# A change to a kernel

A Trainium2 kernel in raw Bass. Each change is traced through the code before it is run; then its result is given, and at the end why.

## The inputs

From the reference program:

~~~python
D_MODEL = 1024
BATCH = 1
SEQ = 1024
DEPTH = 2
GRID_W = 64
CTX_LEN = 256
EPS = 1e-6
F_GROUPS = 4
F_GDIM = 64
F_WIDTH = F_GROUPS * F_GDIM
NA_HEADS = 8
HEAD_DIM = 64
NA_WIDTH = NA_HEADS * HEAD_DIM
NA_WIN_R = 8
NA_WIN_C = 16
ATTN_SCALE = HEAD_DIM ** -0.5
ROPE_BASE = 10000.0
ROPE_HALF = HEAD_DIM // 2
ROPE_PER_AXIS = HEAD_DIM // 4
CONV_WIDTH = 256
CONV_K = 3
N_BRANCH = 3
COL_F = 0
COL_Q = COL_F + F_WIDTH
COL_K = COL_Q + NA_WIDTH
COL_V = COL_K + NA_WIDTH
COL_CX = COL_V + NA_WIDTH
COL_CB = COL_CX + CONV_WIDTH
COL_CC = COL_CB + CONV_WIDTH
COL_G = COL_CC + CONV_WIDTH
IN_WIDTH = COL_G + N_BRANCH * D_MODEL
N_EXPERTS = 16
N_GROUPS = 4
EXPERTS_PER_GROUP = N_EXPERTS // N_GROUPS
TOPK_GROUPS = 1
TOP_K = 2
D_EXPERT = 512
MOE_BLOCK = 128
kernel_name = 'hybrid_fourier_na_conv_grouped_moe_dit'
_drawn_inputs = setup_inputs
def setup_inputs(seed: int = 0) -> dict:
    key = jax.random.key(seed)
    ks = jax.random.split(key, 24)
    D = D_MODEL
    def nrm(k, shape, scale):
        return jax.random.normal(k, shape, jnp.float32) * scale
    return {
        'x': nrm(ks[0], (BATCH, SEQ, D), 1.0),
        'c': nrm(ks[1], (BATCH, D), 1.0),
        'ctx': nrm(ks[2], (BATCH, CTX_LEN, D), 1.0),
        'c_ctx': nrm(ks[3], (D,), 1.0),
        'ada_w': nrm(ks[4], (DEPTH, D, 6 * D), 0.5 * D ** -0.5),
        'ada_b': nrm(ks[5], (DEPTH, 6 * D), 0.02),
        'norm1_g': 1.0 + nrm(ks[6], (DEPTH, D), 0.05),
        'w_in': nrm(ks[7], (DEPTH, D, IN_WIDTH), D ** -0.5),
        'qn_g': 1.0 + nrm(ks[8], (DEPTH, HEAD_DIM), 0.05),
        'kn_g': 1.0 + nrm(ks[9], (DEPTH, HEAD_DIM), 0.05),
        'rpb': nrm(ks[10], (DEPTH, NA_HEADS, 2 * NA_WIN_R - 1, 2 * NA_WIN_C - 1), 0.2),
        'conv_w': nrm(ks[11], (DEPTH, CONV_K, CONV_WIDTH), CONV_K ** -0.5),
        'w_f': nrm(ks[12], (DEPTH, F_WIDTH, D), F_WIDTH ** -0.5),
        'w_na': nrm(ks[13], (DEPTH, NA_WIDTH, D), NA_WIDTH ** -0.5),
        'w_cv': nrm(ks[14], (DEPTH, CONV_WIDTH, D), CONV_WIDTH ** -0.5),
        'w_o': nrm(ks[15], (DEPTH, D, D), D ** -0.5),
        'norm2_g': 1.0 + nrm(ks[16], (DEPTH, D), 0.05),
        'router_w': nrm(ks[17], (D, N_EXPERTS), D ** -0.5),
        'router_b': nrm(ks[18], (N_EXPERTS,), 0.01),
        'w1': nrm(ks[19], (DEPTH, N_EXPERTS, D, D_EXPERT), D ** -0.5),
        'w3': nrm(ks[20], (DEPTH, N_EXPERTS, D, D_EXPERT), D ** -0.5),
        'w2': nrm(ks[21], (DEPTH, N_EXPERTS, D_EXPERT, D), D_EXPERT ** -0.5),
    }
def setup_inputs(seed=0):
    import zlib
    import numpy as np
    out = dict(_drawn_inputs(seed))
    spreads = {}
    factors = {'qn_g': 5.909, 'kn_g': 5.512, 'rpb': 6.499}
    for name, (base, spread) in spreads.items():
        noise = np.random.default_rng([zlib.crc32(name.encode()), seed]).standard_normal(out[name].shape)
        drawn = base * np.exp(spread * noise) if base else spread * noise
        out[name] = __import__('jax').numpy.asarray(drawn.astype(out[name].dtype))
    for name, factor in factors.items():
        out[name] = (out[name] * factor).astype(out[name].dtype)
    return out
~~~

## The kernel

This version passes the check below. Parts that the changes do not touch are left out, as marked.

~~~python
import concourse.bass as bass
from concourse import mybir
from contextlib import ExitStack
import numpy as np
F32 = mybir.dt.float32
F32R = mybir.dt.float32r
I32 = mybir.dt.int32
ALU = mybir.AluOpType
ACT = mybir.ActivationFunctionType
AX = mybir.AxisListType
P = 128
D = 1024
# ... lines 13 to 77 left out
def hybrid_backbone(nc, a, out):
    with ExitStack() as es:
# ... lines 80 to 113 left out
        names = {"stage": 0, "used": 0, "pool": 0}
        def sem(name):
            n = names["used"]
            names["used"] += 1
# ... lines 118 to 152 left out
        for n, (stage, args) in enumerate(stages):
            names.update(stage=n, used=0)
# ... lines 155 to 161 left out
PLAN_USED = 96
# ... lines 163 to 185 left out
def apart(eng, passed):
    eng.sem_inc(passed, 1)
# ... lines 188 to 249 left out
def arrive_and_project(s, layer, last):
# ... lines 251 to 325 left out
    with nc.Block() as block:
        @block.sync
        def _(sp):
# ... lines 329 to 351 left out
            else:
                used = sp.value_load(s["plan"][0:1, PLAN_USED:PLAN_USED + 1], min_val=1, max_val=48)
                sp.wait_ge(s["y_added"], used // 2 * 32 + 48)
                apart(sp, s_go)
# ... lines 356 to 770 left out
def conv_branch(s, layer, last):
# ... lines 772 to 795 left out
    s_x, s_g, s_u, s_y = sem("conv_x"), sem("conv_gate"), sem("conv_u"), sem("conv_y")
# ... lines 797 to 804 left out
    with nc.Block() as block:
# ... lines 806 to 821 left out
        def _(pe):
            turn = None
            for n, (j, (t0, tn, _)) in enumerate(work):
                if n == 0:
                    continue
                if n >= 2:
                    pe.wait_ge(s_g, n - 1)
# ... lines 829 to 851 left out
        def _(act):
            for k in range(KD):
                act.activation(whi[1][:, k], wb[:, 1, k], ACT.Copy).then_inc(s_whi, 1)
            for n, (j, (t0, tn, _)) in enumerate(work):
# ... lines 856 to 860 left out
                act.activation(YC[:, j, t0:t0 + tn], banks[3 * (n % 2) + 1][:, 0:tn], ACT.Copy).then_inc(s_g, 1)
            act.wait_ge(s_g, len(work))
        @block.vector
        def _(dve):
# ... lines 865 to 881 left out
            for n, (j, (t0, tn, off)) in enumerate(work):
# ... lines 883 to 899 left out
                for t0, tn, off in segs:
# ... lines 901 to 910 left out
                    dve.wait_ge(s_g, n + 1)
# ... lines 912 to 915 left out
def fourier_branch(s, layer, last):
# ... lines 917 to 933 left out
    with nc.Block() as block:
# ... lines 935 to 1033 left out
    to = attention_inputs(s)[2][(pair * 6 + k) % 3]
# ... lines 1035 to 1037 left out
def attention(s, layer, last):
# ... lines 1039 to 1095 left out
    with nc.Block() as block:
# ... lines 1097 to 1367 left out
def gates_and_merge(s, layer, last):
# ... lines 1369 to 1434 left out
    with nc.Block() as block:
# ... lines 1436 to 1638 left out
        def _(pool):
            def clear():
                if ada:
                    pool.wait_ge(s_rs, 32)
                pool.memset(zeros, 0.0).then_inc(s_zero, 1)
            def body(i, b, final, modulate):
                for n, (q, span) in enumerate(work):
                    if q == 0:
                        continue
                    t0, tn = spans[span]
                    c = b * 2 * NS + n - NS
                    pool.wait_ge(s_pr, i * U + (b * U + n + 4))
                    pool.wait_ge(s_mg, i * (2 * NS) + (c + 2))
                    to = MERGED[:, bass.ds(i + b, 1), t0:t0 + tn].rearrange("p o n -> p (o n)")
                    apart(pool, s_pool)
                    pool.tensor_tensor(to, to, prod[c % 2][:, 0:tn], ALU.add).then_inc(s_mg, 1)
            pool.sem_inc(s_mg, 2)
            chunks(pool, body, None, clear)
            pool.wait_ge(s_mg, 2 + KD * NS * 2)
def broadcast_columns(s, pe, columns, bank):
    for j, col in enumerate(columns):
        mm = pe.matmul(bank[:, j * P:(j + 1) * P], col.broadcast_to([P, P]), s["ident"][:], start=True, stop=True)
    return mm
def mix_and_route(s, layer, last):
    nc, sem, place, vec, mod, banks, part = (s[k] for k in ("nc", "sem", "place", "vec", "mod", "banks", "part"))
    NQ = NTX if last else NT
    NW = 1 if last else 2
    MERGED, MLO, MHI = merged_rows(s, last), part(A_R, KD, SEQ if last else TOK), part(A_H, NT, KD, P)
    at = A_R + KD * TOK
    wo = [place(A_ATT, KD, 512), place(at, KD, 512)]
    wlo = [part(A_ATT, KD, 512), part(at, KD, 512)]
    whi = [part(A_ATT + 4096, KD, 512), part(at + 4096, KD, 512)]
    g1 = place(A_ATT + 8192, 2, D)
    X, H2 = [place(i * D, D) for i in range(3)], [place((3 + i) * D, D) for i in range(3)]
    mul, add = place(6 * D, 2, D), place(8 * D, 2, D)
    HT2 = [place(A_H + t * D, KD, P) for t in range(NQ)]
    junk = [place(A_H + t * D, D) for t in range(NQ)]
    at = A_R + KD * TOK + 8192
    tmp = [place(at + i * 512, 512) for i in range(2)]
    at += D
    rw = place(at, KD, RW)
    rt = place(at + KD * RW, RT_TOTAL)
    ones = place(at + KD * RW + RT_TOTAL, P)
    at += KD * RW + RT_TOTAL + P
    tri, thr, iota = rt[:, RT_TRI:RT_TRI + P], rt[:, RT_THR:RT_THR + NT], rt[:, RT_IOTA:RT_IOTA + EXP]
    desc, start = rt[:, RT_DESC:RT_DESC + EXP], rt[:, RT_START:RT_START + EXP]
    upto, row = rt[:, RT_UPTO:RT_UPTO + EXP], rt[:, RT_ROW:RT_ROW + 1]
    fold = rt[:, RT_FOLD:RT_FOLD + EXP]
    free = [at]
    def cell(*dims):
        at, size = free[0], int(np.prod(dims))
        free[0] += (size + 7) // 8 * 8
        return place(at, *dims)
    S, M, OH = ([cell(*dims) for _ in range(2)] for dims in ((2, EXP), (2, EXP), (2, 2 * EXP)))
    MS = [cell(EXP) for _ in range(2)]
    SB, T1, T2 = cell(2, EXP), cell(2, EXP), cell(2, 2 * EXP)
    hi, both, top, mark = cell(8, 2), cell(8, 2), cell(8), cell(8)
    one, wd, fd = cell(2), cell(2, 2), cell(2, 2)
    sq, root, rstd, sqh = cell(NT), cell(NT), cell(NT), cell(4)
    nb, acc, nbr, cmp, cols, before = cell(8), cell(EXP), cell(EXP), cell(EXP), cell(8), cell(EXP)
    parts = [cell(P) for _ in range(2)]
    info, infof = s["info"], s["info"][:].bitcast(F32)
    dest, plan = s["dest"], s["plan"]
    s_w = [sem(f"w_o_loaded_{i}") for i in range(2)]
    s_xl, s_xst, s_hst = ([sem(f"{name}_{i}") for i in range(3)] for name in ("x_loaded", "x_stored", "h2_stored"))
    s_ld, s_init = sem("constants_loaded"), sem("slots_emptied")
    s_whi, s_wlo, s_mhi, s_mlo = sem("weights_hi"), sem("weights_lo"), sem("merged_hi"), sem("merged_lo")
    s_g1, s_rows, s_one = [sem(f"g1_rows_{w}") for w in range(2)], [sem(f"norm_rows_{w}") for w in range(2)], sem("ones")
    s_mm, s_t, s_x = sem("out_product"), sem("gated_out"), sem("x_updated")
    s_sq, s_rt, s_r, s_a, s_h2 = sem("squares2"), sem("root2"), sem("rstd2"), sem("rows_scaled2"), sem("h2_ready")
    s_half = sem("half_square")
    s_tn, s_tc, s_lg, s_sg = sem("h2_turned"), sem("h2_turned_copied"), sem("logits"), sem("router_scores")
    s_c, s_m, s_wt = sem("routing_step"), sem("chosen"), sem("weights_known")
    s_ms = sem("chosen_before")
    s_pt, s_ptc = sem("logit_parts"), sem("logit_parts_copied")
    s_pp, s_rk, s_dest = sem("ranks"), sem("ranks_read"), sem("slots_known")
    s_cnt, s_nb, s_up, s_cols, s_row = sem("counts"), sem("blocks"), sem("blocks_upto"), sem("plan_columns"), \
        sem("plan_rows")
    s_sent, s_zero, s_w1 = s["pool_dma_sem"]("tokens_sent"), sem("no_tokens_before"), sem("w1_loaded")
    w13 = place(A_W13, 2, 2 * KD, DE)
    w2 = place(A_W13 + 32768, 2, DE // P, D)[:, 0]
    s_w0, s_w2 = sem("w13_loaded"), sem("w2_loaded")
    def order(t, h):
# ... lines 1722 to 1728 stand in the diff
            def load_x(t):
                rows = s["x_rows"][t * P:(t + 1) * P]
                if layer == 0:
                    rows = s["a"]["x"][0][t * P:(t + 1) * P] if t < NTX else \
                        s["a"]["ctx"][0][(t - NTX) * P:(t - NTX + 1) * P]
                sp.dma_start(X[t % 3], rows).then_inc(s_xl[t % 3], 16)
            def load_rows(w):
                row = s["mod_rows"][layer, w:w + 1]
                sp.dma_start(g1[:, w], row[:, 0:D].broadcast_to([P, D])).then_inc(s_g1[w], 16)
                sp.dma_start(mul[:, w], s["gain_rows"][2 * layer + w:2 * layer + w + 1].broadcast_to([P, D]))\
                    .then_inc(s_rows[w], 16)
                sp.dma_start(add[:, w], row[:, D:2 * D].broadcast_to([P, D])).then_inc(s_rows[w], 16)
            load_x(0)
            for i in range(2):
                rows = slice(4 * i, 4 * i + 4)
                sp.dma_start(wo[1][:, rows], s["a"]["w_o"][layer, 1, :, rows]).then_inc(s_w[i], 16)
            load_rows(0)
            load_x(1)
            load_x(2)
            sp.dma_start(rw, s["a"]["router_w"]).then_inc(s_ld, 16)
            sp.dma_start(rt, s["a"]["routing"]).then_inc(s_ld, 16)
            sp.dma_start(info[:].rearrange("p t j c -> p (t j c)"), s["a"]["info_rows"]).then_inc(s_ld, 16)
            sp.dma_start(s["slot_info"], s["a"]["info_empty"]).then_inc(s_init, 16)
            for t in range(NQ):
                if t == NQ - 1:
                    if last:
                        sp.wait_ge(s_mm, 2 * NQ)
                        sp.dma_start(w13[:, 1], s["a"]["w13"][layer, 0]).then_inc(s_w0, 16)
                        sp.dma_start(w2, s["a"]["w2"][layer, 0]).then_inc(s_w2, 16)
                    else:
                        sp.wait_ge(s_lg, 8)
                        sp.dma_start(w13[:, 0, KD:], s["a"]["w13"][layer, 0, :, KD:]).then_inc(s_w0, 16)
                sp.wait_ge(s_x, updated(t))
                to = s["out"][0] if last else s["x_rows"]
                sp.dma_start(to[t * P:(t + 1) * P], X[t % 3]).then_inc(s_xst[t % 3], 16)
                sp.wait_ge(s_h2, t + 1 if t < NQ - 1 else NQ + 1)
                sp.dma_start(s["h2_rows"][t * P:(t + 1) * P], H2[t % 3]).then_inc(s_hst[t % 3], 16)
                if t + 3 < NQ:
                    sp.wait_ge(s_xst[t % 3], 16 * (t // 3 + 1))
                    load_x(t + 3)
                if t == 2 and not last:
                    load_rows(1)
                if t == 6:
                    sp.wait_ge(s_lg, 4)
                    sp.dma_start(w13[:, 0, 0:KD], s["a"]["w13"][layer, int(last), :, 0:KD]).then_inc(s_w1, 16)
            sp.wait_ge(s_w1, 16)
            sp.wait_ge(s_w0, 16)
            if not last:
                sp.dma_start(w2, s["a"]["w2"][layer, 0]).then_inc(s_w2, 16)
            sp.wait_ge(s_w2, 16)
            for q in range(3):
                sp.wait_ge(s_xst[q], 16 * len(range(q, NQ, 3)))
                sp.wait_ge(s_hst[q], 16 * len(range(q, NQ, 3)))
        @block.tensor
        def _(pe):
            def product(t, h, turned=None):
                n = order(t, h)
                if n >= 4:
                    pe.wait_ge(s_t, n - 3)
                if h == 0:
                    pe.wait_ge(s_mlo, t + 1)
                for k in range(KD):
                    if t == 0:
                        pe.wait_ge(s_wlo, h * KD + k + 1)
                    mm = split_product(pe, banks[n % 4][:], (MHI[:, t, k, :], MLO[:, k, t * P:(t + 1) * P]),
                                       (whi[h][:, k, :], wlo[h][:, k, :]), k == 0, k == KD - 1)
                    if turned is not None and k == KD // 2 - 1:
                        logit_parts(turned)
                mm.then_inc(s_mm, 1)
            def turn(t):
                pe.wait_ge(s_h2, t + 1)
                if t:
                    pe.wait_ge(s_tc, 2 * t)
                for h in range(2):
                    if t == NQ - 1 and h:
                        pe.wait_ge(s_h2, NQ + 1)
                    for j in range(4):
                        mm = pe.transpose(banks[4 + h][:, j * P:(j + 1) * P],
                                          H2[t % 3][:, (4 * h + j) * P:(4 * h + j + 1) * P], s["ident"][:])
                    mm.then_inc(s_tn, 1)
# ... lines 1809 to 1947 left out
        def _(dve):
# ... lines 1949 to 1956 left out
            def update(t, h):
# ... lines 1958 to 1963 left out
                if h == 0:
                    dve.wait_ge(s_xl[t % 3], 16 * (t // 3 + 1))
# ... lines 1966 to 2041 left out
                dve.wait_ge(s_wt, p + 1)
                dve.tensor_copy(dest[:, :, 2 * p:2 * p + 2], fd).then_inc(s_dest, 1)
            dve.memset(ones, 1.0).then_inc(s_one, 1)
            dve.memset(MS[1], 0.0).then_inc(s_zero, 1)
            dve.wait_ge(s_zero, 1)
            dve.sem_inc(s_wlo, WO_AHEAD)
            for k in range(WO_AHEAD, KD):
                leave_weights(0, k)
            for k in range(KD):
                leave_weights(1, k)
            update(0, 0)
            update(1, 0)
            dve.wait_ge(s_ld, 48)
            update(0, 1)
            norm(0)
            update(1, 1)
            for i in range(2, NQ + 3):
                if i < NQ:
                    update(i, 0)
                if i - 1 < NQ - 1:
                    norm(i - 1)
                if i % 2 and i >= 3:
                    mark_groups(i // 2 - 1)
                if i < NQ:
                    update(i, 1)
                if i % 2 and i >= 3:
                    choose(i // 2 - 1)
                if i == NQ - 1:
                    norm(i)
                if i % 2 and i >= 3:
                    weigh(i // 2 - 1)
                if i % 2 == 0 and i >= 4:
                    locate(i // 2 - 2)
            dve.wait_ge(s_cnt, 1)
            do(dve.tensor_copy(nb[0:EXP, 1:2], banks[6][0:EXP, 32:33]))
            do(dve.tensor_scalar(SB[0:EXP, 0, 0:NT], thr[0:EXP], nb[0:EXP, 1:2], None, ALU.is_lt))
            dve.tensor_reduce(nb[0:EXP, 0:1], SB[0:EXP, 0, 0:NT], AX.X, ALU.add).then_inc(s_nb, 1)
            dve.wait_ge(s_up, 1)
            do(dve.tensor_copy(acc, banks[4][:, 0:EXP]))
            do(dve.tensor_copy(nbr[:, 0:1], acc[:, 0:1]))
            do(dve.tensor_tensor(nbr[:, 1:EXP], acc[:, 1:EXP], acc[:, 0:EXP - 1], ALU.subtract))
            do(dve.tensor_scalar(nbr, nbr, -1.0, float(CAP // P), ALU.mult, ALU.add))
            do(dve.tensor_scalar(cmp, acc, row, None, ALU.is_le))
            do(dve.tensor_reduce(cols[:, 2:3], cmp, AX.X, ALU.add))
            do(dve.tensor_scalar(T1[:, 0], acc, acc[:, EXP - 1:EXP], None, ALU.is_lt))
            do(dve.tensor_reduce(cols[:, 3:4], T1[:, 0], AX.X, ALU.add))
            do(dve.tensor_tensor(T1[:, 0], cmp, nbr, ALU.mult))
            do(dve.tensor_reduce(cols[:, 4:5], T1[:, 0], AX.X, ALU.add))
            do(dve.tensor_tensor(cols[:, 0:1], cols[:, 2:3], cols[:, 3:4], ALU.min))
            dve.tensor_scalar(cols[:, 1:2], cols[:, 4:5], row, float(EXP * CAP // P), ALU.add, ALU.min)\
                .then_inc(s_cols, 1)
            do(dve.tensor_scalar(before, acc, acc[:, EXP - 1:EXP], 2.0, ALU.is_equal, ALU.mult))
            do(dve.tensor_tensor(before, before, acc, ALU.add))
            do(dve.memset(plan[:, PLAN_BEFORE:PLAN_BEFORE + 2], 0))
            do(dve.tensor_copy(plan[:, PLAN_BEFORE + 2:PLAN_BEFORE + EXP + 1], before[0:1, 0:EXP - 1]))
            do(dve.tensor_copy(plan[:, PLAN_USED:PLAN_USED + 1], acc[0:1, EXP - 1:EXP]))
            dve.wait_ge(s_row, 1)
            for j in range(2):
                do(dve.tensor_copy(plan[:, (PLAN_EXPERT, PLAN_START)[j]:(PLAN_EXPERT, PLAN_START)[j] + 48],
                                   banks[5][0:1, j * P:j * P + 48]))
        @block.gpsimd
        def _(pool):
            def leave_merged(t):
                pool.wait_ge(s_mhi, t + 1)
                at = slice(t * P, (t + 1) * P)
                pool.tensor_tensor(MLO[:, :, at], MERGED[:, :, at], MHI[:, t].bitcast(F32), ALU.subtract)\
                    .then_inc(s_mlo, 1)
            def send(t):
                pool.wait_ge(s_dest, t // 2 + 1)
                for j in range(2):
                    pool.indirect_dma_start(
                        out=s["slot_info"], out_offset=bass.IndirectOffsetOnAxis(dest[:, j, t:t + 1], 0),
                        in_=info[:, t, j], in_offset=None).then_inc(s_sent, 16)
            pool.sem_inc(s_mlo, 1)
            for t in range(1, 3):
                leave_merged(t)
            pool.wait_ge(s_init, 16)
            for i in range(2, NQ + 3):
                if i + 1 < NQ:
                    leave_merged(i + 1)
# ... lines 2122 to 2127 stand in the diff
    MAXB = ((SEQ if last else TOK) * 2 + EXP * (P - 1)) // P
    ROUNDS = MAXB // 2
    w13 = place(A_W13, 2, 2 * KD, DE)
    wlo, whi = part(A_W13, 2, 2 * KD, DE), part(A_W13 + 16384, 2, 2 * KD, DE)
    w2 = place(A_W13 + 32768, 2, DE // P, D)
    at = 0
    xb = [place(at + i * D, D) for i in range(2)]
    at += 2 * D
    xhi, xlo = [part(at + i * D, KD, P) for i in range(2)], [part(at + (2 + i) * D, KD, P) for i in range(2)]
    xraw = [place(at + (2 + i) * D, KD, P) for i in range(2)]
    at += 4 * D
    yb = [place(at + i * D, D) for i in range(2)]
    at += 2 * D
    sl, h3, gt = place(at, DE), place(at + DE, DE), place(at + 3 * DE, 4, P)
    gl = h3
    g2 = [place(at + 2 * DE, DE), place(A_W13 + 40960, DE)]
    plan = s["plan"]
    ident = s["ident"]
    PIECES = 4
    PK = 2 * KD // PIECES
    s_w13 = [[sem(f"w13_loaded_{b}_{i}") for i in range(PIECES)] for b in range(2)]
    s_w2 = [sem("w2_loaded_even"), sem("w2_loaded_odd")]
    s_whi, s_split = sem("w13_hi"), sem("w13_split")
    s_xb = [s["pool_dma_sem"](f"slots_loaded_{q}") for q in range(2)]
    s_add = s["y_added"] = s["pool_dma_sem"]("y_added")
    s_ahead, s_free = [sem(f"next_{name}_loaded") for name in ("x", "f", "v")], sem("even_slot_passed")
    s_tail, s_sc, s_b, s_bc = sem("blocks_passed"), sem("scale1_done"), sem("norm_rows"), sem("norm_rows_copied")
    next_rows = [(v, h) for v in (2, 0, 1) for h in range(2)]
    s_nhi, s_nlo, s_room = sem("next_hi"), sem("next_lo"), sem("even_w2_passed")
    s_ig, s_is = ([sem(f"{name}_{q}") for q in range(2)] for name in ("tokens_to_load", "tokens_to_add"))
    togather, toadd = s["togather"], s["toadd"]
    weight = [t[:].bitcast(F32)[:, 1:2] for t in toadd]
    s_tx, s_xh, s_xl, s_h1, s_h3, s_sl, s_g = sem("slots_turned"), sem("slots_hi"), sem("slots_lo"), \
        sem("w1_product"), sem("w3_product"), sem("silu"), sem("gated")
    s_tg, s_gc, s_3c, s_done = sem("gated_turned"), sem("gated_copied"), sem("w3_product_copied"), sem("stores_done")
    s_y, s_yc, s_sp = sem("w2_product"), sem("y_copied"), sem("loads_passed")
    s_pass, s_yz, s_xfirst = sem("gathers_passed"), sem("y_zeroed"), sem("first_slots_lo")
    if last:
        s_g2, s_g2c, s_yg = sem("g2_rows"), sem("g2_rows_copied"), sem("y_times_g2")
    def slot_of(e):
        return (e + last) % 2
    def loaded_ahead(e, i):
        return e == 0 or last and e == 1 and i < PIECES // 2
    def rounds(eng, body):
        used = eng.value_load(plan[0:1, PLAN_USED:PLAN_USED + 1], min_val=1, max_val=MAXB)
        with eng.Fori(0, ROUNDS) as r:
            with eng.If(used > r * 2 + 1):
                body(r)
# ... lines 2176 to 2182 stand in the diff
            for b in range(2):
                sp.sem_inc(s_w2[b], 16)
            def load_w2(e):
                sp.dma_start(w2[:, e % 2], s["a"]["w2"][layer, e]).then_inc(s_w2[e % 2], 16)
            for e in range(EXP):
                b = slot_of(e)
                if e >= 2:
                    before = sp.value_load(plan[0:1, PLAN_BEFORE + e:PLAN_BEFORE + e + 1], min_val=0, max_val=MAXB + 2)
                if e == 1:
                    for q in range(2):
                        sp.wait_ge(s_xb[q], 16)
                for i in range(PIECES):
                    if loaded_ahead(e, i):
                        sp.sem_inc(s_w13[b][i], 16)
                        continue
                    if e >= 2:
                        sp.wait_ge(s_split, e * PIECES + i + 1)
                        if i % (PIECES // 2) == 0:
                            sp.wait_ge((s_h1, s_h3)[2 * i // PIECES], before + 1)
                            apart(sp, s_sp)
                    sp.dma_start(w13[:, b, i * PK:(i + 1) * PK], s["a"]["w13"][layer, e, :, i * PK:(i + 1) * PK])\
                        .then_inc(s_w13[b][i], 16)
                if e == 1:
                    sp.sem_inc(s_w2[0], 16)
                if e >= 2:
                    sp.wait_ge(s_w2[e % 2], 16 * (e // 2 + 1))
                    sp.wait_ge(s_y, before * 2 + 2)
                    apart(sp, s_sp)
                if e >= 1:
                    load_w2(e)
            if not last:
                done = sp.value_load(plan[0:1, PLAN_BEFORE + EXP:PLAN_BEFORE + EXP + 1], min_val=0, max_val=MAXB + 2)
            if not last:
                for s_product in (s_h1, s_h3):
                    sp.wait_ge(s_product, done + 1)
                    apart(sp, s_free)
                sp.dma_start(place(A_H, NT, D)[:, 0:NTX], s["x_rows"][0:SEQ].rearrange("(t p) d -> p t d", p=P))\
                    .then_inc(s_ahead[0], 16)
                for i, (c, n) in enumerate(((0, F_WIDTH), (3, NAW))):
                    sp.dma_start(place(w_rows_at()[0][c], KD, n),
                                 s["a"]["w_rows"][layer + 1, :, KS[c] * KD:KS[c] * KD + n * KD]
                                 .rearrange("p (k n) -> p k n", k=KD)).then_inc(s_ahead[1 + i], 16)
                sp.wait_ge(s_y, done * 2 + 2)
                sp.sem_inc(s_room, 1)
                sp.wait_ge(s_ahead[0], 16)
            for b in range(2):
                for i in range(PIECES):
                    sp.wait_ge(s_w13[b][i], 16 * (EXP // 2))
                sp.wait_ge(s_w2[b], 16 * (EXP // 2 + 1))
        @block.tensor
        def _(pe):
            pe.sem_inc(s_h1, 1)
            pe.sem_inc(s_h3, 1)
            pe.sem_inc(s_y, 2)
            def turn_slots(half, b, n):
                if half == 0:
                    pe.wait_ge(s_xb[b], n // 2 * 16 + 16)
                pe.wait_ge(s_xh, n * 4 + (2 * half + 2))
                for j in range(4):
                    mm = pe.transpose(banks[half][:, j * P:(j + 1) * P],
                                      xb[b][:, (4 * half + j) * P:(4 * half + j + 1) * P], ident[:])
                mm.then_inc(s_tx, 1)
            def up(a, b, e, slot):
                for k in range(KD):
                    if k % PK == 0:
                        pe.wait_ge(s_split, e * PIECES + ((a * KD + k) // PK + 2 * PIECES + 1))
                    mm = split_product(pe, banks[2 + a][:], (xhi[b][:, k, :], xlo[b][:, k, :]),
                                       [w[:, bass.ds(slot, 1), a * KD + k, :].rearrange("p o n -> p (o n)")
                                        for w in (whi, wlo)], k == 0, k == KD - 1)
                mm.then_inc((s_h1, s_h3)[a], 1)
            if last:
                for h in range(2):
                    cols = [s["mod"][:, layer, 5 * KD + 4 * h + j, 0:1] for j in range(4)]
                    broadcast_columns(s, pe, cols, banks[6 + h]).then_inc(s_g2, 1)
                pe.wait_ge(s_g2c, 2)
            keep_turning(s, pe, banks[4], 17 if last else 28)
            for n in range(2):
                turn_slots(0, n, n)
                turn_slots(1, n, n)
            first = pe.value_load(plan[0:1, PLAN_EXPERT:PLAN_EXPERT + 1], min_val=0, max_val=EXP - 1)
            slot = pe.snap(slot_of(first), min_val=0, max_val=1)
# ... lines 2264 to 2268 left out
            def turn_gated(r, b):
                pe.wait_ge(s_g, r * 2 + (b + 2))
# ... lines 2271 to 2274 left out
            def down(r, b, e):
                slot = pe.snap(e % 2, min_val=0, max_val=1)
                evens, odds = pe.snap(e // 2 * 16 + 32), pe.snap((e + 1) // 2 * 16 + 16)
# ... lines 2278 to 2287 left out
            def body(r):
                experts_of = [pe.value_load(plan[0:1, bass.ds(r * 2 + (b + PLAN_EXPERT), 1)], min_val=0, max_val=EXP - 1)
                              for b in range(3)]
                slots = [pe.snap(slot_of(e), min_val=0, max_val=1) for e in experts_of]
                for b in range(2):
                    pe.wait_ge(s_xl, r * 4 + (2 * b + 4))
# ... lines 2294 to 2301 left out
            used = rounds(pe, body)
            R = pe.snap(used // 2)
            e = pe.value_load(plan[0:1, bass.ds(R * 2 + PLAN_EXPERT, 1)], min_val=0, max_val=EXP - 1)
            turn_gated(R, 0)
            down(R, 0, e)
            pe.wait_ge(s_h1, R * 2 + 2)
            pe.wait_ge(s_h3, R * 2 + 2)
            pe.wait_ge(s_y, R * 4 + 4)
# ... lines 2310 to 2312 left out
            if not last:
                pe.wait_ge(s_yc, R * 4 + 4)
                apart(pe, s_tail)
# ... lines 2316 to 2322 left out
        def _(act):
# ... lines 2324 to 2344 left out
            def silu(n):
                act.wait_ge(s_h1, n + 2)
                act.wait_ge(s_g, n + 1)
                act.activation(sl, banks[2][:], ACT.Silu).then_inc(s_sl, 1)
            def copy_h3(n):
                act.wait_ge(s_h3, n + 2)
                act.wait_ge(s_g, n + 1)
# ... lines 2352 to 2359 left out
            def load_to_add(r, b):
                act.wait_ge(s_add, r * 32 + (16 * b + 16))
                apart(act, s_done)
# ... lines 2363 to 2372 left out
            def body(r):
                for b in range(2):
                    act.wait_ge(s_xb[b], r * 16 + 32)
                    apart(act, s_done)
# ... lines 2377 to 2384 left out
            used = rounds(act, body)
            R = act.snap(used // 2)
            if not last:
                copy_gated(R, 0)
            load_to_add(R, 0)
            copy_y(R, 0)
# ... lines 2391 to 2395 left out
            for b in range(2):
                act.wait_ge(s_ig[b], R * 16 + 32)
                act.wait_ge(s_xb[b], R * 16 + 32)
            apart(act, s_done)
        @block.vector
        def _(dve):
# ... lines 2402 to 2425 left out
            if last:
                used = dve.value_load(plan[0:1, PLAN_USED:PLAN_USED + 1], min_val=1, max_val=MAXB)
                dve.wait_ge(s_tg, used // 2 * 2 + 2)
                apart(dve, s_tail)
                dve.tensor_copy(gt.rearrange("p a b -> p (a b)"), banks[4][:]).then_inc(s_gc, 1)
            if not last:
                raw_at, hi_at = w_rows_at()
                pieces = [(0, F_WIDTH, slice(0, KD))] + [(3, NAW, slice(k, k + 4)) for k in (0, 4)]
                for i, (c, n, ks) in enumerate(pieces):
                    raw, hi, lo = place(raw_at[c], KD, n), part(hi_at[c], KD, n), part(raw_at[c], KD, n)
                    dve.wait_ge(s_ahead[min(i, 1) + 1], 16)
                    if i == 1:
                        dve.wait_ge(s_room, 1)
                    dve.tensor_copy(hi[:, ks], raw[:, ks]).then_inc(s_nhi, 1)
                    dve.wait_ge(s_nhi, i + 1)
                    dve.tensor_tensor(lo[:, ks], raw[:, ks], hi[:, ks].bitcast(F32), ALU.subtract).then_inc(s_nlo, 1)
                dve.wait_ge(s_nlo, len(pieces))
                gains = vec[:, V_N1 + (layer + 1) * KD:V_N1 + (layer + 2) * KD]
                dve.tensor_scalar(s["scale1"][:], s["mod"][:, layer + 1, KD:2 * KD, :], 1.0, None, ALU.add)\
                    .then_inc(s_sc, 1)
                dve.wait_ge(s_sc, 1)
                dve.tensor_tensor(s["scale1"][:], s["scale1"][:], gains.unsqueeze(2).broadcast_to([P, KD, 2]),
                                  ALU.mult).then_inc(s_sc, 1)
        @block.gpsimd
        def _(pool):
            pool.sem_inc(s_g, 1)
            pool.sem_inc(s_xl, 2)
            def leave_turned(half, b, n):
                pool.wait_ge(s_xh, n * 4 + (2 * half + 6))
                at = slice(4 * half, 4 * half + 4)
                pool.tensor_tensor(xlo[b][:, at], xraw[b][:, at], xhi[b][:, at].bitcast(F32), ALU.subtract)\
                    .then_inc(s_xl, 1)
            def gate(n):
                pool.wait_ge(s_sl, n + 2)
                pool.wait_ge(s_3c, n + 2)
                pool.tensor_tensor(gl, h3, sl, ALU.mult).then_inc(s_g, 1)
            def gather_rows(b):
                pool.indirect_dma_start(out=xb[b], out_offset=None, in_=s["h2_rows"],
                                        in_offset=bass.IndirectOffsetOnAxis(togather[b][:, 0:1], 0))\
                    .then_inc(s_xb[b], 16)
            def gather(b, n):
                pool.wait_ge(s_ig[b], n // 2 * 16 + 16)
                gather_rows(b)
            def add_rows(b):
                pool.indirect_dma_start(out=s["out"][0] if last else s["acc"],
                                        out_offset=bass.IndirectOffsetOnAxis(toadd[b][:, 0:1], 0),
                                        in_=yb[b], in_offset=None, compute_op=ALU.add).then_inc(s_add, 16)
            for n in range(2):
                gather(n, n)
            for b in range(2):
                pool.memset(yb[b], 0.0).then_inc(s_yz, 1)
            for n in range(2):
                if n:
                    leave_turned(0, n, n)
                    leave_turned(1, n, n)
                pool.wait_ge(s_tx, 2 * n + 2)
                gather(n, n + 2)
                pool.wait_ge(s_yz, n + 1)
                pool.wait_ge(s_is[n], 16)
                if n:
                    gate(0)
                    pool.wait_ge(s_add, 16)
                add_rows(n)
            def add_block(r, b):
                if last:
                    pool.wait_ge(s_g2c, 2)
                    for h in range(2):
                        pool.wait_ge(s_yc, r * 4 + (2 * b + h + 3))
                        apart(pool, s_pass)
                        y = yb[b][:, h * 512:(h + 1) * 512]
                        pool.tensor_tensor(y, y, g2[h], ALU.mult).then_inc(s_yg, 1)
                    pool.wait_ge(s_yg, r * 4 + (2 * b + 2))
                else:
                    pool.wait_ge(s_yc, r * 4 + (2 * b + 4))
                pool.wait_ge(s_add, r * 32 + (16 * b + 32))
                apart(pool, s_pass)
                add_rows(b)
            def body(r):
                for b in range(2):
                    leave_turned(0, b, r * 2 + (b + 2))
                    gate(r * 2 + (b + 1))
                    leave_turned(1, b, r * 2 + (b + 2))
                    pool.wait_ge(s_tx, r * 4 + (2 * b + 6))
                    pool.wait_ge(s_ig[b], r * 16 + 48)
                    apart(pool, s_pass)
                    gather_rows(b)
                    add_block(r, b)
            used = rounds(pool, body)
            add_block(pool.snap(used // 2), 0)
def finish_adds(s, layer, last):
    nc = s["nc"]
    s_go = s["sem"]("adds_passed")
    with nc.Block() as block:
        @block.sync
        def _(sp):
            s["clear_last"](sp)
            used = sp.value_load(s["plan"][0:1, PLAN_USED:PLAN_USED + 1], min_val=1, max_val=48)
            sp.wait_ge(s["y_added"], used // 2 * 32 + 48)
            apart(sp, s_go)
def _constants():
    c = np.zeros((P, C_TOTAL), np.float32)
    c[:, C_ID:C_ID + P] = np.eye(P)
    angle = 2 * np.pi * (np.outer(np.arange(64), np.arange(64)) % 64) / 64
    for i, length in enumerate((SEQ, CTX)):
        for j, m in enumerate((np.cos(angle), -np.sin(angle))):
            m = m / np.sqrt(length * 64)
            at = C_DFT + (2 * i + j) * P
            c[0:64, at:at + 64] = m
            c[64:128, at + 64:at + 128] = m
    angle = 2 * np.pi * (np.outer(np.arange(CTX), np.arange(CTX)) % CTX) / CTX
    d = np.stack([np.cos(angle), np.sin(angle)]).reshape(2, 2, P, CTX).transpose(2, 1, 0, 3)
    c[:, C_DCTX:C_DCTX + 4 * CTX] = d.reshape(P, 4 * CTX)
    c[:, C_SEL:C_SEL + 2] = np.arange(P)[:, None] % 32 == np.arange(2)
    c[:, C_ALT:C_ALT + 2] = 1 - 2 * (np.arange(P)[:, None] % 2)
    for v in range(2):
        for w in range(2):
            c[[w, 32 + w, 64 + w, 96 + w, 2] + [3] * (1 - v), C_PICK + (2 * v + w) * P:C_PICK + (2 * v + w + 1) * P] = 1
    t = np.arange(SEQ)
    inv = np.power(np.float32(10000.0), -np.arange(HD // 4, dtype=np.float32) / np.float32(HD // 4))
    ang = np.concatenate([(t // GRID_W).astype(np.float32)[:, None] * inv,
                          (t % GRID_W).astype(np.float32)[:, None] * inv], 1).astype(np.float32)
    cos, sin = np.cos(ang), np.sin(ang)
    trig = np.stack([np.concatenate([cos, cos], 1), np.concatenate([-sin, sin], 1)])
    trig = trig.reshape(2, NTX, P, HD).transpose(2, 0, 1, 3).astype(np.float32)
    dft = []
    for first, step, tiles in ((0, 4, FOLD2), (2, 4, FOLD2), (1, 2, FOLD)):
        angle = 2 * np.pi * (np.outer(np.arange(tiles * P), np.arange(first, SEQ // 2, step)) % SEQ) / SEQ
        part = np.stack([np.cos(angle), np.sin(angle)])
        dft.append(part.reshape(2, tiles, P, -1).transpose(0, 2, 1, 3).reshape(2, P, -1))
    dft = np.concatenate(dft, 2)
    return c, trig, dft.astype(np.float32)
def _routing():
    r = np.zeros((P, RT_TOTAL), np.float32)
    r[:, RT_TRI:RT_TRI + P] = np.triu(np.ones((P, P)), 1)
    r[:, RT_THR:RT_THR + NT] = P * np.arange(NT)
    r[:, RT_IOTA:RT_IOTA + EXP] = np.arange(EXP)
    r[:, RT_DESC:RT_DESC + EXP] = 32 - np.arange(EXP)
    r[:, RT_START:RT_START + EXP] = CAP * np.arange(EXP)
    r[0:EXP, RT_UPTO:RT_UPTO + EXP] = np.triu(np.ones((EXP, EXP)))
    r[:, RT_ROW] = np.arange(P)
    r[:, RT_FOLD:RT_FOLD + EXP] = np.arange(P)[:, None] % RW == np.arange(EXP)
    rows = np.zeros((P, NT, 2, 2), np.int32)
    rows[..., 0] = (np.arange(P)[:, None] + P * np.arange(NT))[:, :, None]
    empty = np.zeros((SLOTS, 2), np.int32)
    empty[:, 0] = TOK + np.arange(SLOTS) % P
    return r, rows.reshape(P, NT * 4), empty
def _bias_places():
    places = np.zeros((6, P, LOCAL), np.int64)
    for rb in range(2):
        for case, cb in enumerate((0, 1, 3)):
            r, c = (x.reshape(-1, 1) for x in np.meshgrid(np.arange(BLOCK_R) + rb * BLOCK_R,
                                                          np.arange(BLOCK_C) + cb * BLOCK_C, indexing="ij"))
            kr, kc = (x.reshape(1, -1) for x in np.meshgrid(np.arange(KEY_R) + rb * 4,
                                                            np.arange(KEY_C) + KEY_C0[cb], indexing="ij"))
            r0 = np.clip(r - WIN_R // 2, 0, ROWS - WIN_R)
            c0 = np.clip(c - WIN_C // 2, 0, GRID_W - WIN_C)
            inside = (kr >= r0) & (kr < r0 + WIN_R) & (kc >= c0) & (kc < c0 + WIN_C)
            at = (kr - r + WIN_R - 1) * RPB_C + kc - c + WIN_C - 1
            places[rb * 3 + case] = np.where(inside, at, RPB_R * RPB_C)
    return places
def kernel(**inputs):
    import concourse.bacc as bacc
    from concourse.bass_utils import run_bass_kernel_spmd as run
    def arr(name):
        return np.asarray(inputs[name])
    def columns(v):
        return v.reshape(-1, P).T
    vectors = np.zeros((P, V_TOTAL), np.float32)
    vectors[:, V_C:V_C + 2 * KD:2] = columns(arr("c")[0])
    vectors[:, V_C + 1:V_C + 2 * KD:2] = columns(arr("c_ctx"))
    for layer in range(DEPTH):
        vectors[:, V_ADAB + layer * 48:V_ADAB + (layer + 1) * 48] = columns(arr("ada_b")[layer])
# ... lines 2598 to 2641 left out
~~~

## The check

Each version is built for the chip and then run in the instruction-level simulator with its race detector on. The run must end, and the outputs must be finite and agree with the reference within bounds. A version can fail by a data race, a semaphore race, a deadlock, NaN or inf, wrong values, a read of memory that it has not written, or a refusal by the build. The simulator fills memory that was never written with NaN and refuses most reads of bytes that still belong to an earlier tile.

## Change 1, to the kernel above

~~~diff
--- before.py
+++ after.py
@@ -1722,7 +1722,7 @@
         return 2 * h + t if t < 2 else 2 * t + h
     def updated(t):
         return order(t, 1) + 1
-    with nc.Block() as block:
+    with nc.Block(no_gpsimd_drain=True) as block:
         @block.sync
         def _(sp):
             s["clear_last"](sp)
@@ -2122,6 +2122,7 @@
                 if i % 2 == 0 and i >= 4:
                     send(i - 4)
                     send(i - 3)
+            pool.wait_ge(s_mlo, NQ)
             pool.wait_ge(s_sent, 32 * NQ)
 def experts(s, layer, last):
     nc, sem, place, banks, part, vec = (s[k] for k in ("nc", "sem", "place", "banks", "part", "vec"))
@@ -2176,7 +2177,7 @@
         return used
     def block_start(eng, n):
         return eng.value_load(plan[0:1, bass.ds(n + PLAN_START, 1)], min_val=0, max_val=EXP * CAP // P) * P
-    with nc.Block() as block:
+    with nc.Block(no_gpsimd_drain=True) as block:
         @block.sync
         def _(sp):
             s["clear_last"](sp)
~~~

### Trace

1. Hunks.
   - Hunk 1: the `mix_and_route` block becomes `nc.Block(no_gpsimd_drain=True)`. It touches the Pool accesses there, among them `MLO`, `dest`, `info`, `slot_info`, `s_mlo`, `s_sent`.
   - Hunk 2: adds `pool.wait_ge(s_mlo, NQ)` before `pool.wait_ge(s_sent, 32 * NQ)`.
   - Hunk 3: same argument on the `experts` block: `xlo`, `gl`, `yb`, `xb`, `s_xl`, `s_g`, `s_yz`, `s_yg`, `s_xb`, `s_add`.

   No buffer, bank or index moves.

2. Can the new wait be met? `pool.sem_inc(s_mlo, 1)` gives 1. `leave_merged(1)` and `leave_merged(2)` give 3. The loop calls `leave_merged(i + 1)` while `i + 1 < NQ`: i=2 gives 4, and i=NQ-2 calls `leave_merged(NQ - 1)`, giving NQ. With NQ=8 the total is 8; for the larger row count the formula is the same. The maximum equals the wait, so it neither hangs nor passes early. Each tensor_tensor first waits on `s_mhi >= t + 1`, and `leave_merged` is unchanged.

3. Is all Pool compute of `mix_and_route` finished at block end? Its only compute writes are the `MLO` subtractions, each attached to `s_mlo`. The Trainium skill's PSUM page says an increment attached to an engine instruction fires at its completion, so the wait at NQ covers the last one. The PE also waits `s_mlo >= t + 1`, reaching NQ.

4. Are the sends finished? `send(i - 4)` and `send(i - 3)` run at i=4, 6, ..., NQ+2, hence t=0..NQ-1. Each makes two DMAs of 16, so 32*NQ in all; for NQ=8 that is 256. The final wait demands the full count. The DMA page requires the full increment before the data counts as landed, and that holds. No Pool work of this block outlives it.

5. Experts, head. The two memsets of `yb` raise `s_yz` to 2, and Pool waits `s_yz, n + 1` up to 2. The first adds wait on `s_is`, and the second waits `s_add >= 16`.

6. Experts, gates. `s_g` starts at 1, `gate(0)` makes it 2, and each round adds two. Suppose used=17, so R=8. The last round calls `gate(16)`, and the total is 18. `turn_gated(R, 0)` waits `r * 2 + (b + 2)` = 18. The last gate is covered by the PE.

7. Gathers. Each `s_xb[b]` receives 32 in the head and 16 per round: 32+16R, or 160. Act ends with `act.wait_ge(s_xb[b], R * 16 + 32)` = 160 for both b. Covered, with the index loads beside it through `s_ig`.

8. Multiplication by g2 (last layer). `add_block(R, 0)` raises `s_yg` to 4R+2 = 34 and waits `r * 4 + (2 * b + 2)` = 34 before `add_rows`. Covered.

9. The final add. Increments are 32 in the head, 32R in rounds and 16 at the end: 32R+48 = 304. `finish_adds` waits `used // 2 * 32 + 48` = 304, and the same printed wait stands in `arrive_and_project`. The DMA is followed beyond the block by a named semaphore. Whether every next-stage writer of `yb` follows that wait lies in omitted lines.

10. The remaining Pool compute is `leave_turned`. `s_xl` starts at 2, the head adds 2, and each round adds 4, so it ends at 4R+4 = 36. The printed PE wait is `r * 4 + (2 * b + 4)`: for r=7, b=1 that is 34. Does anything see 35 and 36, the surplus slot 17? No printed line does. Closing waits after the rounds stand on PE (`s_h1`, `s_h3`, `s_y`), with lines 2310 to 2312 omitted just after them, and 2391 to 2395 omitted on Act. A final `s_xl` wait may be there; it cannot be read. If absent, the split of slot 17 would meet the next stage's writes and `clear_last` unordered.

11. How exposed is that split? After it Pool waits `s_tx`, issues a gather, waits for the last `s_yc`, and issues the final add. Its gather's full completion is awaited by Act. The GPSIMD page says Pool instructions are no barrier between Q7 cores, so this alone does not prove completion; it only makes lateness unlikely in time.

12. Weighing. Hunks 1 and 2 close exactly, at NQ and 32*NQ. In `experts`, gates, gathers, products and adds all have final waits outside the drain. The riskiest access is the last `xlo` write, with `s_xl` 4R+4, whose closing line is not printed; a clear race or data race is the alternative. No printed line establishes a fault, so the forecast is a pass with that reserve.

Verdict before the run: it passes the check (chance of passing: 73 in 100).

### Result

The version failed with a semaphore race.

~~~text
SemaphoreRace: SP (I-12996) clears semaphore 129:slots_lo_6 from 60 to 0 but is not ordered after these increments of it, which may then land after it:
  Pool (I-12937) (incremented it to 60)
~~~

## Trying a fix

Step 10 found it. The message's `slots_lo_6` is `s_xl` in `experts`: 60 equals 4R+4 with R=14, the last `leave_turned` increment by Pool (I-12937), unordered before SP (I-12996) clears it. Pool must wait for that total before the block ends.

~~~diff
--- before.py
+++ after.py
@@ -2513,5 +2513,7 @@
                     add_block(r, b)
             used = rounds(pool, body)
-            add_block(pool.snap(used // 2), 0)
+            R = pool.snap(used // 2)
+            pool.wait_ge(s_xl, R * 4 + 4)
+            add_block(R, 0)
 def finish_adds(s, layer, last):
     nc = s["nc"]
~~~

The start gives 2, the head 2 and each round 4, so R * 4 + 4 is exactly reachable by Pool alone and covers both surplus splits, their semaphore increments and `xlo` writes. `add_block` keeps its own waits and `apart` before the DMA. Other printed Pool compute has closing waits. The remaining risk is a later semaphore or an omitted next-stage write of `yb` that the first race hid. Chance of passing: 86 in 100.

The patched version passed the check.

The run confirms that Pool's wait for `R * 4 + 4` orders the last splits before SP's clear. It does not confirm a chip, on which the patched version was not run. The patch cures the fault and keeps all three hunks. It also holds the final add back until the last split is complete, an order that this race did not need. "Pool must wait" is too narrow: a wait for that total on PE or Act before the block ends would also serve.

## Why change 1 failed

The rule, from the message: a clear must be ordered after every earlier increment of its semaphore. In the passing kernel the closing Pool drain of `experts` ordered the last one, and `no_gpsimd_drain=True` removed it. The split before it stands ahead of the last `gate` in Pool's queue. PE waits for that gate in `turn_gated(R, 0)`, which likely explains why one increment is listed.

On a chip, the GPSIMD page lets Q7 cores lag one another, and no page cited here says that the later gather and add DMAs prove the split complete. Much work precedes the clear, so actual harm is unclear and not run.

The trace in hindsight. Steps 11 and 12 went wrong. Step 11 set the open count of step 10 aside as "unlikely in time", although an ordering check does not weigh time and the same step said that the Q7 argument "does not prove completion". Step 12 turned the open count into a pass.

Printed evidence pointed the other way. Hunk 2 adds `pool.wait_ge(s_mlo, NQ)` where the drain goes, while the fully printed Pool stream of `experts` ends at `add_block(pool.snap(used // 2), 0)` with no counterpart for `s_xl`. The patched version supplies it. Slot 17 in the trace's example is never multiplied, so no consumer needs the last count.

Step 10 missed a distinction when it called the whole split of slot 17 unordered if no `s_xl` wait stood in the omitted lines. Its first half is ordered by the last gate. And with `last`, Pool's `s_yg` wait follows a later Pool product and, each core being FIFO, covers the split too. Without `last` no such product exists, so the reported stage is likely a non-last layer. The other recounts (`s_mlo`, `s_sent`, `s_g`, `s_xb`, `s_add`) hold.

To carry over. When a block's closing Pool drain is removed, compare each Pool compute semaphore's final value with the largest value any engine waits for before the block ends, especially where a pipeline prepares a surplus slot nobody consumes. A shortfall leaves the later clear unordered, however much time lies between, unless something that reaches the clearing engine covers it, such as the awaited increment of a later Pool compute instruction, an explicit drain on Pool before the block ends, or the clearing engine's own wait for the final value.
